# A change to a kernel

A Trainium2 kernel in Tile. Each change is traced through the code before it is run; then its result is given, and at the end why.

## The inputs

From the reference program:

~~~python
D_MODEL = 1024
BATCH = 1
SEQ = 1024
DEPTH = 1
DEC_BATCH = 1
DEC_SEQ = 32
PAST_LEN = 512
CHUNK = 64
HEAD_DIM = 64
ATT_WIDTH = D_MODEL // 2
N_HEADS = ATT_WIDTH // HEAD_DIM
N_KV_HEADS = N_HEADS // 2
GQA_GROUP = N_HEADS // N_KV_HEADS
ROT_DIM = HEAD_DIM // 4
ROPE_THETA = 500000.0
IDX_HEADS = 8
IDX_DIM = 64
TOPK_MAX = 256
RWKV_WIDTH = D_MODEL - ATT_WIDTH
RWKV_HEADS = RWKV_WIDTH // HEAD_DIM
W_LORA = 32
A_LORA = 32
G_LORA = 96
SHIFT_WIDTH = 3 * RWKV_WIDTH + W_LORA + A_LORA + G_LORA
PROJ_WIDTH = N_HEADS * HEAD_DIM + 2 * N_KV_HEADS * HEAD_DIM + IDX_HEADS * IDX_DIM + IDX_DIM + IDX_HEADS + SHIFT_WIDTH
D_FF = 4 * D_MODEL
NORM_EPS = 1e-6
GN_EPS = 64e-5
L2_EPS = 1e-12
kernel_name = 'hybrid_dsa_rwkv7_stream_step'
_drawn_inputs = setup_inputs
def setup_inputs(seed: int = 0) -> dict:
    key = jax.random.key(seed)
    ks = iter(jax.random.split(key, 40))
    def nrm(shape, scale):
        return jax.random.normal(next(ks), shape, jnp.float32) * scale
    L = DEPTH
    return {
        'x_prompt': nrm((BATCH, SEQ, D_MODEL), 1.0),
        'x_sample': nrm((DEC_BATCH, DEC_SEQ, D_MODEL), 1.0),
        'cache_k': nrm((L, DEC_BATCH, PAST_LEN, N_KV_HEADS, HEAD_DIM), 1.0),
        'cache_v': nrm((L, DEC_BATCH, PAST_LEN, N_KV_HEADS, HEAD_DIM), 1.0),
        'cache_kidx': nrm((L, DEC_BATCH, PAST_LEN, IDX_DIM), 1.0),
        'state_wkv': nrm((L, DEC_BATCH, RWKV_HEADS, HEAD_DIM, HEAD_DIM), 0.3),
        'state_shift': nrm((L, DEC_BATCH, 1, SHIFT_WIDTH), 1.0),
        'norm_mix': 1.0 + nrm((L, D_MODEL), 0.02),
        'w_in': nrm((L, D_MODEL, PROJ_WIDTH), D_MODEL ** -0.5),
        'q_gain': 1.0 + nrm((L, HEAD_DIM), 0.02),
        'k_gain': 1.0 + nrm((L, HEAD_DIM), 0.02),
        'kidx_ln_g': 1.0 + nrm((L, IDX_DIM), 0.02),
        'kidx_ln_b': nrm((L, IDX_DIM), 0.02),
        'mu_shift': jax.random.uniform(next(ks), (L, SHIFT_WIDTH), jnp.float32),
        'w0': nrm((L, RWKV_WIDTH), 0.5),
        'w2': nrm((L, W_LORA, RWKV_WIDTH), 0.5 * W_LORA ** -0.5),
        'a0': nrm((L, RWKV_WIDTH), 0.1),
        'a2': nrm((L, A_LORA, RWKV_WIDTH), 0.5 * A_LORA ** -0.5),
        'g2': nrm((L, G_LORA, RWKV_WIDTH), G_LORA ** -0.5),
        'k_k': 0.85 + nrm((L, RWKV_WIDTH), 0.05),
        'k_a': 1.0 + nrm((L, RWKV_WIDTH), 0.05),
        'r_k': nrm((L, RWKV_HEADS, HEAD_DIM), 0.1),
        'ln_x_g': 1.0 + nrm((L, RWKV_WIDTH), 0.02),
        'ln_x_b': nrm((L, RWKV_WIDTH), 0.02),
        'w_out': nrm((L, D_MODEL, D_MODEL), D_MODEL ** -0.5),
        'norm_ffn': 1.0 + nrm((L, D_MODEL), 0.02),
        'w_ff1': nrm((L, D_MODEL, D_FF), D_MODEL ** -0.5),
        'w_ff2': nrm((L, D_FF, D_MODEL), D_FF ** -0.5),
    }
def setup_inputs(seed=0):
    import zlib
    import numpy as np
    out = dict(_drawn_inputs(seed))
    spreads = {}
    factors = {'q_gain': 33.895,
     'kidx_ln_g': 2.737,
     'kidx_ln_b': 3.117,
     'k_k': 25.26,
     'ln_x_g': 7.378,
     'ln_x_b': 7.515,
     'norm_ffn': 3.21}
    for name, (base, spread) in spreads.items():
        noise = np.random.default_rng([zlib.crc32(name.encode()), seed]).standard_normal(out[name].shape)
        drawn = base * np.exp(spread * noise) if base else spread * noise
        out[name] = jnp.asarray(drawn.astype(out[name].dtype))
    for name, factor in factors.items():
        out[name] = (out[name] * factor).astype(out[name].dtype)
    return out
~~~

## The kernel

This version passes the check below. Parts that the changes do not touch are left out, as marked.

~~~python
import numpy as np
T=1056
OUTSHAPES={'y_prompt':(1024,1024),'y_sample':(32,1024),'k_prompt':(1024,256),'v_prompt':(1024,256),'kidx_prompt':(1024,64),
 'wkv_prompt':(8,64,64),'shift_prompt':(1696,),'k_sample':(32,256),'v_sample':(32,256),'kidx_sample':(32,64),'wkv_sample':(8,64,64),'shift_sample':(1696,)}
RAW=['w0','a0','x_prompt','x_sample','cache_k','cache_v','cache_kidx','state_wkv','w_in','w2','a2','g2','w_out','w_ff1','w_ff2']
def rope():
    inv=np.float32(500000.0)**(-np.arange(0,16,2,dtype=np.float32)/np.float32(16))
    pos=np.concatenate([np.arange(1024),512+np.arange(32),np.zeros(96)]).astype(np.float32)
    ang=(pos[:,None]*inv[None,:]).astype(np.float32)
    c=np.cos(ang.astype(np.float64)).astype(np.float32); s=np.sin(ang.astype(np.float64)).astype(np.float32)
    r=np.stack([np.concatenate([c,c],1),np.concatenate([-s,s],1)])
    return np.ascontiguousarray(r.reshape(2,9,128,16).transpose(0,2,1,3))
def gmask():
    s=np.arange(64)
    m=np.zeros((128,128),np.float32)
    m[:64,:64]=s[:,None]<s[None]; m[64:,:64]=m[:64,:64]
    m[:64,64:]=s[:,None]<=s[None]; m[64:,64:]=m[:64,64:]
    return m
def col(v,n=128):
    return np.ascontiguousarray(np.asarray(v).reshape(-1,128).T)
def padc(v):
    o=np.zeros((128,1),np.float32); o[:len(v),0]=v; return o
def shiftcols(v):
    return np.concatenate([padc(v[1536:1600]),padc(v[1600:1696])]+[padc(v[g*512+hp*128:g*512+hp*128+128]) for hp in range(4) for g in range(3)],1)
def pvec(I):
    f=lambda n:I[n][0]
    cols=[col(f('norm_mix')),col(f('norm_ffn')),
          shiftcols(f('mu_shift')),shiftcols(I['state_shift'][0,0,0]),
          col(f('w0')),col(f('a0')),col(f('k_k')),col(f('k_a')),col(f('r_k').reshape(-1)),col(f('ln_x_g')),col(f('ln_x_b'))]
    return np.ascontiguousarray(np.concatenate(cols,1).astype(np.float32))
def pack(I):
    A={n:np.ascontiguousarray(I[n]) for n in RAW}
# ... lines 33 to 39 left out
    A['eye16']=np.tile(np.eye(16,dtype=np.float32).reshape(1,256),(128,1))
# ... lines 41 to 52 left out
AF = mybir.ActivationFunctionType
ALU = mybir.AluOpType
AX = mybir.AxisListType
PSUM = bass.MemoryType.PSUM
DRAM = bass.MemoryType.DRAM
FMAX = 3.4028234663852886e38
BIG = 3.0e38
T = 1056
NT = 9
D = 1024
DEC = -0.5 * float(np.exp(-0.5))
TB = [(0, 352), (352, 352), (704, 352)]
ZB = [(1536, 64), (1600, 96)] + [(g * 512 + hp * 128, 128) for hp in range(4) for g in range(3)]
def rows_of(t):
    return 128 if t < 8 else 32
def keys_of(t):
    return 128 * (t + 1) if t < 8 else 544
class K:
    pass
def runs(o):
    r = []
    for a, n in o:
        if r and r[-1][0] + r[-1][1] == a:
            r[-1] = (r[-1][0], r[-1][1] + n)
        else:
            r.append((a, n))
    return r
def flat(a):
    return a.rearrange("p a b -> p (a b)")
def load_consts(S):
    nc, cp, I = S.nc, S.cp, S.I
    S.ident = cp.tile([128, 128], F32, name="ident")
    S.pv = cp.tile([128, I["pvec"].shape[1]], F32, name="pv")
    S.mhalf = cp.tile([128, 32], F32, name="mhalf")
    nc.gpsimd.memset(S.mhalf, -0.5)
    S.shl = cp.tile([128, 2, 14], F32, name="shl")
def shift_rows(S, rp, ps):
    nc, O = S.nc, S.O
    p = ps.tile([128, 512], F32, name="pr", bufs=PRB)
    nc.tensor.transpose(p[:28, :128], S.shl.rearrange("p a b -> p (a b)"), S.ident)
    so = S.rs.tile([28, 128], F32, name="tmp", bufs=2)
    nc.scalar.copy(so, p[:28, :128])
    for s, o in enumerate((O["shift_prompt"], O["shift_sample"])):
        nc.sync.dma_start(o[0:1536].rearrange("(a b) -> a b", a=12), so[s * 14:s * 14 + 12])
        nc.sync.dma_start(o[1536:1600].rearrange("(a b) -> a b", a=1), so[s * 14 + 12:s * 14 + 13, 0:64])
        nc.sync.dma_start(o[1600:1696].rearrange("(a b) -> a b", a=1), so[s * 14 + 13:s * 14 + 14, 0:96])
def rsqrt_small(S, out, in_, n):
    S.nc.gpsimd.tensor_tensor(out, in_, S.mhalf[:in_.shape[0], :n], op=ALU.pow)
def rms_rows(S, pool, x, xj, gbc, out, r):
    nc = S.nc
    ss = pool.tile([128, 3], F32, name="ss", bufs=2)[:r]
    nc.scalar.activation(xj, x, AF.Square, accum_out=ss[:, 0:1])
    nc.vector.tensor_scalar(ss[:, 1:2], ss[:, 0:1], 1.0 / D, 1e-6, op0=ALU.mult, op1=ALU.add)
    rsqrt_small(S, ss[:, 2:3], ss[:, 1:2], 1)
    nc.vector.scalar_tensor_tensor(out, x, ss[:, 2:3], gbc[:r], op0=ALU.mult, op1=ALU.mult)
def transpose_split(S, ps, tag, xs, hi, lo, t, r):
    nc = S.nc
    for q in range(2):
        pt = ps.tile([128, 4, 128], F32, name=tag, bufs=2)
        for b in range(4):
            f = (q * 4 + b) * 128
            nc.tensor.transpose(pt[:, b, :r], xs[:, f:f + 128], S.ident[:r, :r])
        dst = (slice(None), slice(q * 4, q * 4 + 4), slice(t * 128, t * 128 + r))
        nc.scalar.copy(hi[dst], pt[:, :, :r])
        nc.vector.tensor_tensor(lo[dst], pt[:, :, :r], hi[dst].bitcast(F32), op=ALU.subtract)
def phase_a(S, pwx, pwy, pa, pi, px, xp, ps, late):
    nc, I, O = S.nc, S.I, S.O
    w_in = I["w_in"][0]
    xh = xp.tile([128, 8, T], F32R, name="xh")
    xl = xp.tile([128, 8, T], F32R, name="xl")
    cs = pa.tile([128, NT, 16], F32, name="cs")
    sn = pa.tile([128, NT, 16], F32, name="sn")
    gains = pa.tile([128, 4, 64], F32, name="gains")
    def wprep(tag, o, n, dve=True):
        W = []
        pool, size = {"x": (pwx, 328), "y": (pwy, 512), "z": (late.get("pz"), 128)}[tag]
        for k in range(8):
            raw = pwx.tile([128, 512], F32, name="wraw", bufs=3)
            c = 0
            for a, m in runs(o if isinstance(o, list) else [(o, n)]):
                nc.sync.dma_start(raw[:, c:c + m], w_in[k * 128:(k + 1) * 128, a:a + m])
                c += m
            hi = pool.tile([128, size], F32R, name="wh" + tag, bufs=8)
            lo = pool.tile([128, size], F32R, name="wl" + tag, bufs=8)
            (nc.vector.tensor_copy if dve and k % HIM < HID else nc.scalar.copy)(hi[:, :n], raw[:, :n])
            nc.gpsimd.tensor_tensor(lo[:, :n], raw[:, :n], hi[:, :n].bitcast(F32), op=ALU.subtract)
            W.append((hi, lo))
        return W
    gbc = px.tile([128, D], F32, name="gbc")
    def x_load(t):
        r = rows_of(t)
        x = px.tile([128, D], F32, name="x", bufs=3)[:r]
        nc.sync.dma_start(x, I["x_prompt"][0][t * 128:t * 128 + r] if t < 8 else I["x_sample"][0])
        return x
    def x_tile(t, x):
        r = rows_of(t)
        rms_rows(S, px, x, junk2[:r], gbc, x, r)
        transpose_split(S, ps, "pt", x, xh, xl, t, r)
        if t == 8:
            for i, y in enumerate((xh, xl)):
                nc.gpsimd.tensor_copy(S.xs[:, :, 32 * i:32 * i + 32], y[:, :, 1024:T])
    def proj_tok(z, t, W, n):
        r = rows_of(t)
        acc = ps.tile([128, 512], F32, name="acc", bufs=ACB)
# ... lines 157 to 172 left out
    def rope(z, t, H):
        r = z.shape[0]
        t1 = pa.tile([128, 12, 16], F32, name="rt1", bufs=2)[:r, :H]
        t2 = pa.tile([128, 12, 16], F32, name="rt2", bufs=2)[:r, :H]
        c = cs[:r, t][:, None, :].to_broadcast([r, H, 16])
        s0 = sn[:r, t, 0:8][:, None, :].to_broadcast([r, H, 8])
        s1 = sn[:r, t, 8:16][:, None, :].to_broadcast([r, H, 8])
        nc.gpsimd.tensor_tensor(t1, z[:, :, 0:16], c, op=ALU.mult)
        nc.gpsimd.tensor_tensor(t2[:, :, 0:8], z[:, :, 8:16], s0, op=ALU.mult)
        nc.gpsimd.tensor_tensor(t2[:, :, 8:16], z[:, :, 0:8], s1, op=ALU.mult)
        nc.gpsimd.tensor_tensor(z[:, :, 0:16], t1, t2, op=ALU.add)
    iw = pa.tile([128, NT, 8], F32, name="iw")
    G = S.tk.tile([128, 4096], F32, name="G")
    S.sc, c = {4: G[:, 0:640], 8: G[:, 640:1304]}, 0
    for t in SLS[1]:
        n = 128 * (t + 1)
        S.sc[t] = S.late[:, c:c + n]
        c += n
    for t in (2, 3):
        S.sc[t] = S.tk.tile([128, 128 * (t + 1)], F32, name="AR", bufs=4)
    TK = []
    for SL in SLS:
        X = K()
        TK.append(X)
        X.SL, X.exact = SL, SL is SLS[0]
        for a, d in (("cnt", F32), ("nac", I32), ("cnd", I32), ("cns", F32), ("need", F32)):
            setattr(X, a, S.tk.tile([128, len(SL)], d, name=a + str(len(SL))))
        X.off = S.tk.tile([128, 2, len(SL)], F32, name="off" + str(len(SL)))
    ones = S.tk.tile([128, 1], F32, name="ones")
    nc.gpsimd.memset(ones, 1.0)
    junk, junk2 = [S.tk.tile([128, 1024], BF16, name="AR", bufs=4) for _ in range(2)]
    kiA = pi.tile([128, 1024], F32R, name="kiA")
    kiB = pi.tile([128, 1024], F32R, name="kiB")
    ksA = pi.tile([128, 544], F32R, name="ksA")
    ksB = pi.tile([128, 544], F32R, name="ksB")
    KN = {}
    def key_T(A, B, col, src, r):
        pt = ps.tile([128, 512], F32, name="pt", bufs=2)
        nc.tensor.transpose(pt[:, :r], flat(src), S.ident[:r, :r])
        nc.scalar.copy(A[:, col:col + r], pt[:, :r])
        nc.vector.tensor_tensor(B[:, col:col + r], pt[:, :r], A[:, col:col + r].bitcast(F32), op=ALU.subtract)
    def key_tile(t, W):
        r = rows_of(t)
        z = pa.tile([128, 328], F32, name="za", bufs=2)[:r]
# ... lines 217 to 219 left out
        st = pa.tile([128, 8], F32, name="st", bufs=2)[:r]
        nc.vector.tensor_reduce(st[:, 0:1], ik, AX.X, ALU.add)
        nc.vector.tensor_scalar(st[:, 1:2], st[:, 0:1], 1.0 / 64, None, op0=ALU.mult)
        xc = pa.tile([128, 64], F32, name="xc", bufs=2)[:r]
        nc.vector.tensor_scalar(xc, ik, st[:, 1:2], None, op0=ALU.subtract)
        jk = pa.tile([128, 64], F32, name="jk", bufs=2)[:r]
# ... lines 226 to 228 left out
        kn = pa.tile([128, 64], F32, name="kn", bufs=KNB)[:r]
# ... lines 230 to 235 left out
    def key_turn(t):
        r = rows_of(t)
        k2 = pa.tile([128, 2, 64], F32, name="ck", bufs=2)[:r]
        nc.gpsimd.tensor_copy(k2, KN.pop(t)[:, None, :].to_broadcast([r, 2, 64]))
        if t < 8:
            key_T(kiA, kiB, t * 128, k2, r)
        else:
            key_T(ksA, ksB, 512, k2, r)
    def cache_keys():
        for c in range(4):
            ck = pa.tile([128, 2, 64], F32, name="ck", bufs=2)
            for i in range(2):
                nc.sync.dma_start(ck[:, i], I["cache_kidx"][0, 0, c * 128:(c + 1) * 128])
            key_T(ksA, ksB, c * 128, ck, 128)
    def idx_tile(t, W):
        r = rows_of(t)
        z = pa.tile([128, 512], F32, name="zq", bufs=ZQB)[:r]
        proj_tok(z, t, W, 512)
        rope(z.rearrange("p (h d) -> p h d", h=8), t, 8)
        pt = ps.tile([128, 4, 128], F32, name="pt", bufs=2)
        for b in range(4):
            nc.tensor.transpose(pt[:, b, :r], z[:, b * 128:(b + 1) * 128], S.ident[:r, :r])
        qs = late["pj"].tile([128, 4, 2, 128], F32R, name="qs", bufs=2)
# ... lines 259 to 263 left out
        sc = S.sc[t]
        n = keys_of(t)
        A, B = (ksA, ksB) if t == 8 else (kiA, kiB)
        for h in range(8):
            w = iw[:r, t, h:h + 1]
            rl = late["pj"].tile([128, 1024], F32, name="rl", bufs=2)
            for c0 in range(0, n, 512):
                c1 = min(n, c0 + 512)
                pd = ps.tile([128, 512], F32, name="pd", bufs=6 - ACB)
# ... lines 273 to 280 left out
        if t < 8:
            nc.vector.memset(sc[0:64, n - 64:n], -1e38)
    def count(X, op, get, sc):
        for j, t in enumerate(X.SL):
            r = rows_of(t)
            n = S.sc[t].shape[1]
            jk = junk if X.exact or not hasattr(S, "at") else S.at.tile([128, 1024], BF16, name="junk", bufs=1)
            nc.vector.tensor_scalar(jk[:r, :n], sc[t][:r, :n], get(j, r), None, op0=op, op1=ALU.add,
                                    accum_out=X.cnt[:r, j:j + 1])
    def topk(X):
        cnt, nac, cnd, need, cns = X.cnt, X.nac, X.cnd, X.need, X.cns
        cf = cnd.bitcast(F32)
        def c_of(j, r):
            return cf[:r, j:j + 1]
        count(X, ALU.is_ge, lambda j, r: 0.0, S.sc)
        nc.vector.tensor_scalar(nac, cnt, 256.0, -1.0, op0=ALU.is_lt, op1=ALU.mult)
        nc.vector.tensor_scalar(cnd, nac, 1 << 30, None, op0=ALU.bitwise_xor)
        yield
        for i in range(30, -1, -1):
            if X.exact:
                count(X, ALU.is_lt, c_of, S.sc)
            else:
                for j, t in enumerate(X.SL):
                    r = rows_of(t)
                    n = S.sc[t].shape[1]
                    j2 = junk2 if i > LATE else S.at.tile([128, 1024], BF16, name="junk", bufs=1)
                    nc.scalar.activation(j2[:r, :n], S.sc[t][:r, :n], AF.Sign, bias=c_of(j, r), scale=-1.0,
                                         accum_out=cnt[:r, j:j + 1])
            nc.vector.tensor_tensor(nac, cnt, X.off[:, 0] if X.exact else X.off[:, 1], op=ALU.is_gt)
            nc.vector.scalar_tensor_tensor(cnd, nac, i, cnd, op0=ALU.logical_shift_left, op1=ALU.bitwise_xor)
            if i:
                nc.vector.tensor_scalar(cnd, cnd, 1 << (i - 1), None, op0=ALU.bitwise_xor)
            yield
        nc.vector.tensor_scalar(need, cf, 1.17549435e-38, None, op0=ALU.is_ge)
        nc.vector.scalar_tensor_tensor(need, cf, -1.17549435e-38, need, op0=ALU.is_le, op1=ALU.add)
        nc.vector.tensor_tensor(cf, cf, need, op=ALU.mult)
        if not X.exact:
            count(X, ALU.is_gt, c_of, S.sc)
            for j, t in enumerate(X.SL):
                r = rows_of(t)
                n = S.sc[t].shape[1]
                s = S.sc[t][:r, :n]
                e = S.at.tile([128, 1024], F32, name="s", bufs=XPB)[:r, :n]
                nc.vector.tensor_scalar(e, s, c_of(j, r), BIG, op0=ALU.is_le, op1=ALU.mult)
                nc.vector.tensor_tensor_reduce(out=e, in0=e, in1=s, op0=ALU.add, op1=ALU.min, scale=1.0, scalar=FMAX,
                                               accum_out=cns[:r, j:j + 1])
                yield
            nc.vector.tensor_scalar(need, cnt, 256.0, None, op0=ALU.is_ge)
            nc.vector.tensor_tensor(cns, cns, cf, op=ALU.subtract)
            nc.vector.tensor_tensor(cns, cns, need, op=ALU.mult)
            nc.vector.tensor_tensor(cf, cns, cf, op=ALU.add)
        nc.vector.tensor_scalar(cns, cf, -1.0, None, op0=ALU.mult)
        for j, t in enumerate(X.SL):
# ... lines 334 to 336 left out
            cum = (S.eq[j % 2] if X.exact else S.at.tile([128, 1024], F32, name="s", bufs=XPB))[:r, :g.shape[1]]
# ... lines 338 to 347 left out
    def norm_tile(t, W, H, gain, dst):
        r = rows_of(t)
        n = H * 64
        z = pa.tile([128, 512], F32, name="zq", bufs=ZQB)[:r, :n]
        proj_tok(z, t, W, n)
        qk = z.rearrange("p (h d) -> p h d", h=H)
        sq = pa.tile([128, 8, 64], F32, name="sq", bufs=1)[:r, :H]
        nc.scalar.square(sq, qk)
        st = pa.tile([128, 2, 8], F32, name="stq", bufs=2)[:r, :, :H]
# ... lines 357 to 363 left out
    def zs_block(i, W, o_, pool, mu1):
        zc, m = ZB[i]
        zm = pool.tile([128, T], F32, name="zm", bufs=ZMB)[:m]
        tm = pool.tile([128, T], F32, name="tm", bufs=ZMB)[:m]
        mu = S.pv[:m, 16 + i:17 + i]
        nc.gpsimd.memset(tm[:, 0:1], 0.0)
        for b, (o, n) in enumerate(TB):
            acc = ps.tile([128, 512], F32, name="acc", bufs=ACB)
# ... lines 372 to 380 left out
            with S.tc.high_priority(EVP) if i in EVI else nullcontext():
                if b == 2:
                    nc.scalar.copy(S.shl[:m, :, zc // 128 + (zc == 1600)], acc[:m, 319:352:32])
                if b in ZMD:
                    nc.vector.tensor_scalar(zm[:, o:o + n], acc[:m, :n], mu1[:m, i:i + 1], None, op0=ALU.mult)
# ... lines 386 to 390 left out
        nc.sync.dma_start(S.zsd[zc:zc + m], zm)
    tk = [topk(X) for X in TK]
    def main():
        pend = [x_load(0)]
        nc.sync.dma_start(gbc, I["norms"][0:1].partition_broadcast(128))
        nc.sync.dma_start(S.ident, I["ident"])
        pend.append(x_load(1))
        nc.vector.memset(S.sc[8][:, 544:664], FMAX)
        for X in TK:
            nc.gpsimd.memset(X.cnt, 0.0)
            nc.gpsimd.memset(X.cns, 0.0)
            for j, t in enumerate(X.SL):
                n = S.sc[t].shape[1]
                for i in range(2):
                    nc.gpsimd.memset(X.off[:, i, j:j + 1], float(n - 256 - 256 * i))
# ... lines 406 to 435 left out
    def step(n):
        calls[0] += 1
        for i, g in enumerate(tk):
            m = min(n if i == 0 else calls[0] % 2, left[i])
            left[i] -= m
            for _ in range(m):
                next(g)
    mu1 = pwx.tile([128, 14], F32, name="mu1")
    def main2():
        nc.gpsimd.memset(S.shl, 0.0)
        nc.gpsimd.tensor_scalar(mu1, S.pv[:, 16:30], -1.0, 1.0, op0=ALU.mult, op1=ALU.add)
        W = late["W"]
# ... lines 448 to 452 left out
        for t in range(NT):
            norm_tile(t, Wn, 8, 0, S.qd[t * 128:t * 128 + rows_of(t)])
            if t == 8:
                S.mb[7] = S.mp.tile([128, 1024], BF16, name="mb7")
            step(STEP)
    gs = [("x", [0]), ("y", [2, 5, 8, 11]), ("x", [3, 6]), ("y", [9, 12]), ("x", [4, 7]), ("z", [10]), ("x", [13, 1])]
    def cols(j):
        o = [(1608 + ZB[i][0], ZB[i][1]) for i in gs[j][1]]
        return o, sum(n for _, n in o)
    def main3(pool, j0, j1):
        for j in range(j0, j1):
            W = late["W"]
# ... lines 465 to 479 left out
    def masks():
        for _ in tk[0]:
            pass
        return tk[1]
    return main, main2, main3, masks
PAR = (slice(0, 64), slice(64, 128))
def rwkv_setup(S):
    nc, I = S.nc, S.I
    S.gm = S.rs.tile([128, 128], F32, name="gm")
    nc.sync.dma_start(S.gm, I["gmask"])
    S.bones = S.rs.tile([128, 2], F32, name="bones")
    nc.sync.dma_start(S.bones, I["bones"])
    bone2 = S.rs.tile([128, 128], F32, name="tmp", bufs=2)
    nc.sync.dma_start(bone2, I["bone2"])
    S.cen = S.rs.tile([128, 128], F32, name="cen")
    nc.vector.scalar_tensor_tensor(S.cen, bone2, -1.0 / 64, S.ident, op0=ALU.mult, op1=ALU.add)
    S.lm = S.rs.tile([128, 34], F32, name="lm")
    nc.sync.dma_start(S.lm, I["lanes"])
    S.ones = S.rs.tile([128, 64], F32, name="ones")
    nc.gpsimd.memset(S.ones, 1.0)
    S.hv = S.rs.tile([128, 4, 4], F32, name="hv")
# ... lines 501 to 503 left out
    S.g2 = S.rs.tile([96, 512], F32, name="g2")
    nc.sync.dma_start(S.g2, I["g2"][0])
    w = S.rs.tile([32, 2, 512], F32, name="tmp", bufs=2)
    nc.sync.dma_start(w[:, 0], I["w2"][0])
    nc.sync.dma_start(w[:, 1], I["a2"][0])
    S.w3 = S.rs.tile([96, 2, 512], F32R, name="w3")
# ... lines 510 to 512 left out
def eng(S, name, u):
    return S.nc.gpsimd if name in (POOLU0 if u == 0 else POOLU) else S.nc.vector
def rwkv_front(S, u, U, B):
# ... lines 516 to 518 left out
    U.n, U.NC, U.w, U.t0, U.u = n, NC, w, t0, u
    U.done = U.tokens = 0
    wr = S.rs.tile([32, 2, 256], F32, name="tmp", bufs=2)[:, :, :n]
    nc.sync.dma_start(wr[:, 0], S.zsd[1536:1568, t0:t0 + n])
    nc.sync.dma_start(wr[:, 1], S.zsd[1568:1600, t0:t0 + n])
    k_ = S.rs.tile([128, 4, 256], F32, name="k", bufs=1)
    def load(g, z):
        nc.sync.dma_start(z[:, :, :n], S.zsd[g * 512:g * 512 + 512, t0:t0 + n].rearrange("(h p) t -> p h t", p=128))
    load(1, k_)
    nc.scalar.activation(wr[:, 0], wr[:, 0], AF.Tanh)
    wa = S.rs.tile([96, 2, 256], F32R, name="wa", bufs=1)[:, :, :n]
# ... lines 530 to 533 left out
    def tmp():
        return S.rs.tile([128, 4, 256], F32, name="tmp", bufs=2)[:, :, :n]
    def lora(i, out):
        for g in range(2):
            p = S.ps.tile([128, 2, 256], F32, name=S.pr[0], bufs=S.pr[1])
            for h in range(2):
                hp = 2 * g + h
                nc.tensor.matmul(p[:, h, :n], S.w3[:, i, hp * 128:hp * 128 + 128], wa[:, i], start=True, stop=True)
            for h in range(2):
                hp = 2 * g + h
                nc.scalar.activation(out[:, hp], p[:, h, :n], AF.Tanh, scale=0.5, bias=S.hv[:, 2 + i, hp:hp + 1])
    sq = tmp()
    for hp in range(4):
# ... lines 547 to 552 left out
    tha = S.rf.tile([128, 4, 256], F32, name="tha", bufs=1)[:, :, :n]
    lora(1, tha)
    yield
    D1 = S.rf.tile([128, 4, 4, 65], F32, name="D1", bufs=1)[:, :, :NC, :w + 1]
    nc.gpsimd.memset(D1[:, :, :, 0], 0.0)
    for hp in range(4):
# ... lines 559 to 562 left out
    U.stage = 1
    r_ = S.rs.tile([128, 4, 256], F32, name="r", bufs=1)
    load(0, r_)
    r = r_[:, :, :n]
    kk = S.rf.tile([128, 4, 256], F32, name="kk", bufs=1)[:, :, :n]
# ... lines 568 to 571 left out
    Ep = S.rf.tile([128, 4, 4, 65], F32, name="Ep", bufs=1)[:, :, :NC, :w + 1]
# ... lines 573 to 575 left out
    U.PC = S.rs.tile([128, 4, 4], F32, name="PC", bufs=3)
    nc.gpsimd.tensor_copy(U.PC[:, :NC].rearrange("p c h -> p h c"), Ep[:, :, :, w])
    f = tmp()
    for hp in range(4):
# ... lines 580 to 586 left out
    KB = S.P[U.i % 2].tile([128, 4, 4, 2, 64], F32, name="KB", bufs=1)
    U.KB = KB
    if w < 64:
        nc.gpsimd.memset(KB[:, 0, :, :, w:64], 0.0)
    def chunked(dst, a, E, e):
        e.tensor_tensor(dst, a, E, op=ALU.mult)
    def by_chunk(a):
        return a.rearrange("p h (c t) -> p h c t", t=w)
    for par in range(2):
# ... lines 596 to 599 left out
    for hp in range(4):
        nc.vector.scalar_tensor_tensor(rk[:, hp], r[:, hp], S.pv[:, 60 + hp:61 + hp], k[:, hp], op0=ALU.mult, op1=ALU.mult)
    U.bst = head_stat(S, S.ps, rk, n, "bst")
    U.stage = 2
    yield
    U.AR = []
    U.G = S.G[U.i % 2]
    for c in range(NC):
        while B and B.done <= c:
            yield
        AR = S.P[U.i % 2].tile([128, 4, 2, 64], F32, name="AR", bufs=4)
# ... lines 611 to 615 left out
        p = [S.ps.tile([128, 4, 128], F32, name=S.pr[0], bufs=S.pr[1]) for _ in range(2)]
        for hp in range(4):
            for par in range(2):
                nc.tensor.matmul(p[par][:, hp], KB[PAR[par], c, hp].rearrange("p a b -> p (a b)"),
                                 AR[PAR[par], hp].rearrange("p a b -> p (a b)"), start=True, stop=True)
        for par in range(2):
            nc.vector.tensor_tensor(U.G[:, par, c], p[par], S.gm[:, None, :].to_broadcast([128, 4, 128]), op=ALU.mult)
# ... lines 623 to 625 left out
    U.finish = lane_inverse(S, U, nc.vector if u in DINV else nc.gpsimd)
    S.fronts += 1
    yield
def rwkv_prelude(S, rp, U):
    nc = S.nc
    n, t0 = U.n, U.t0
    U.v = v = rp.tile([128, 4, 256], F32, name="v", bufs=2)[:, :, :n]
    nc.sync.dma_start(v, S.zsd[1024:1536, t0:t0 + n].rearrange("(h p) t -> p h t", p=128))
    U.zg = zg = rp.tile([96, 256], F32, name="zg", bufs=2)
    nc.sync.dma_start(zg[:, :n], S.zsd[1600:1696, t0:t0 + n])
    nc.scalar.activation(zg[:, :n], zg[:, :n], AF.Tanh, scale=0.5)
    nc.vector.tensor_scalar(zg[:, :n], zg[:, :n], 0.5, 0.5, op0=ALU.mult, op1=ALU.add)
def rwkv_tokens(S, rp, ps, U, c):
    nc, w = S.nc, U.w
    KBs = rp.tile([128, 2, 4, 64], F32, name="KBs", bufs=TOKB)
    VU = rp.tile([128, 2, 4, 64], F32, name="VU", bufs=TOKB)
    if w < 64:
        nc.gpsimd.memset(VU, 0.0)
    for par in range(2):
        p = ps.tile([128, 4, 64], F32, name=TOKP[0], bufs=TOKP[1])
        for hp in range(4):
            nc.tensor.transpose(p[:, hp], U.KB[PAR[par], c, hp].rearrange("p a b -> p (a b)"), S.ident[PAR[par], PAR[par]])
        nc.scalar.copy(KBs[:, par], p)
    p = ps.tile([64, 4, 2, 64], F32, name=TOKP[0], bufs=TOKP[1])
    for hp in range(4):
        nc.tensor.transpose(p[:w, hp].rearrange("p a b -> p (a b)"), U.v[:, hp, c * w:c * w + w], S.ident)
    for par in range(2):
        nc.scalar.copy(VU[par * 64:par * 64 + w, par], p[:w, :, par])
    U.tokens = c + 1
    return KBs, VU
def rwkv_join(S, ps, U):
    nc = S.nc
    X1 = U.X1.rearrange("p (c h) t -> p c h t", c=4)
    def pc():
        return ps.tile([128, 512], F32, name="pr", bufs=PRB).rearrange("p (a b c) -> p a b c", a=4, b=4)
    p = pc()
    for cc in range(4):
        for hp in range(4):
            for par, b in ((0, 64), (1, 0)):
                nc.tensor.matmul(p[b + 32:b + 64, cc, hp], U.G[b:b + 32, par, cc, hp, 32:64], X1[b:b + 32, cc, hp],
                                 start=True, stop=True)
    for par, b in ((0, 64), (1, 0)):
        nc.scalar.copy(X1[b + 32:b + 64], p[b + 32:b + 64])
    p = pc()
    for cc in range(4):
        for hp in range(4):
# ... lines 672 to 674 left out
    for par, b in ((0, 64), (1, 0)):
        nc.scalar.copy(U.G[b:b + 32, par, :, :, 32:64], p[b:b + 32])
def head_stat(S, ps, sq, n, name="rn"):
    nc = S.nc
    nt = (n + 127) // 128
    r = min(n, 128)
    p = ps.tile([128, 2, 4, 2], F32, name=S.pr[0], bufs=S.pr[1])
    for t in range(nt):
        for hp in range(4):
            nc.tensor.matmul(p[:r, t, hp], sq[:, hp, t * 128:t * 128 + r], S.bones, start=True, stop=True)
    rn = S.rs.tile([128, 16], F32, name=name, bufs=3)[:r, :nt * 8]
    nc.vector.tensor_copy(rn, p[:r, :nt].rearrange("p a b c -> p (a b c)"))
    return rn
def head_bcast(S, ps, rn, n):
    nc = S.nc
    r, nt = rn.shape[0], rn.shape[1] // 8
    x = S.rs.tile([128, 2, 4, 128], F32, name="tmp", bufs=2)[:r, :nt]
    nc.scalar.copy(x.rearrange("p a b (c d) -> p (a b c) d", c=2), rn[:, :, None].to_broadcast([r, nt * 8, 64]))
    for g in range(2):
        p = ps.tile([128, 2, 256], F32, name=S.pr[0], bufs=S.pr[1])
        for h in range(2):
            for t in range(nt):
                nc.tensor.transpose(p[:, h, t * 128:t * 128 + r], x[:, t, 2 * g + h], S.ident[:r, :r])
        yield g, p[:, :, :n]
def lane_inverse(S, U, eng):
    nc = S.nc
    t0 = S.rf2.tile([128, 1024], F32, name="L", bufs=1)
    t1 = S.rf2.tile([128, 1024], F32, name="Yl", bufs=1)
    tm = S.rf2.tile([128, 64], F32, name="tl", bufs=1)
    G = U.G
    def v(t, o, m, w):
        return t[:, o:o + m * w].rearrange("p (a b) -> p a b", a=m)
# ... lines 707 to 710 left out
    def part(par, p, b):
        return G[p:p + 32, par, :, :, 32 * b:32 * b + 32].rearrange("p c h t -> p (c h) t")
# ... lines 713 to 727 left out
    def finish():
        def pj():
            return S.ps.tile([128, 16, 32], F32, name=S.pr[0], bufs=S.pr[1])
# ... lines 731 to 745 left out
        if U.w == 64:
            U.X1 = S.P[0].tile([128, 16, 32], F32, name="X1", bufs=1)
# ... lines 748 to 751 left out
def rwkv_back(S, rp, ps, U, state):
    nc, I, O = S.nc, S.I, S.O
    n, NC, w, u = U.n, U.NC, U.w, U.u
    G, AR = U.G, U.AR
    y = rp.tile([128, 4, 4, 64], F32, name="y", bufs=YB)
    def pc():
        return ps.tile([128, 512], F32, name="pc", bufs=1)
    def quarter(p):
        return p[:, 0:256].rearrange("p (a b) -> p a b", a=4)
# ... lines 761 to 765 left out
    if u == 4:
        st = rp.tile([128, 4, 64], F32, name="st", bufs=3)
        si = S.rs.tile([64, 8, 64], F32, name="tmp", bufs=2)
        nc.sync.dma_start(si, I["state_wkv"][0, 0].rearrange("h v k -> v h k"))
        p = quarter(pc())
        for hp in range(4):
            nc.tensor.transpose(p[:, hp], si[:, 2 * hp:2 * hp + 2].rearrange("p a b -> p (a b)"), S.ident[0:64, 0:64])
        nc.scalar.copy(st, p)
    for c in range(NC):
        KBs, VU = tok[c]
# ... lines 776 to 778 left out
        for hp, par in pairs:
            a, b = PAR[par], PAR[1 - par]
            nc.tensor.matmul(pR[b, hp], G[a, par, c, hp, 0:64], VU[a, par, hp], start=(hp == 0), stop=(first and hp == 3))
        if not first:
            for hp, par in pairs:
                a, b = PAR[par], PAR[1 - par]
                nc.tensor.matmul(pR[b, hp], AR[c][a, hp, 0], st[a, hp], start=False, stop=(hp == 3))
        rh = rp.tile([128, 4, 64], F32, name="rh", bufs=2)
# ... lines 787 to 789 left out
        for hp in range(4):
            for par in range(2):
                b = PAR[1 - par]
                nc.tensor.matmul(pU[b, hp], G[b, par, c, hp, 0:64], rh[b, hp], start=True, stop=True)
        nc.vector.tensor_copy(VU[64:128, 0], pU[64:128])
        nc.scalar.copy(VU[0:64, 1], pU[0:64])
        yield
        pS = quarter(pc())
        for hp in range(4):
            for par in range(2):
                nc.tensor.matmul(pS[PAR[par], hp], KBs[:, par, hp], VU[:, par, hp], start=True, stop=True)
        sn = rp.tile([128, 4, 64], F32, name="st", bufs=3)
        pcb = U.PC[:, c][:, :, None].to_broadcast([128, 4, 64])
        if first:
            nc.vector.tensor_tensor(sn, pS, pcb, op=ALU.mult)
        else:
            nc.vector.tensor_tensor(sn, pS, st, op=ALU.add)
            nc.vector.tensor_tensor(sn, sn, pcb, op=ALU.mult)
        yield
        pY = quarter(ps.tile([128, 512], F32, name="pr", bufs=PRB))
        for hp, par in pairs:
            nc.tensor.matmul(pY[PAR[par], hp], VU[:, par, hp], G[:, par, c, hp, 64:128], start=(hp == 0), stop=(first and hp == 3))
        if not first:
            for hp, par in pairs:
                a = PAR[par]
                nc.tensor.matmul(pY[a, hp], st[a, hp], AR[c][a, hp, 1], start=False, stop=(hp == 3))
        nc.scalar.copy(y[:, :, c], pY)
        st = sn
        U.done = c + 1
# ... lines 819 to 827 left out
    U.done = 4
    state["st"] = st
    if u >= 3:
        p = pc()[0:64].rearrange("p (a b c) -> p a b c", a=2, b=4)
        p2 = ps.tile([128, 512], F32, name="pr", bufs=PRB)[0:64].rearrange("p (a b c) -> p a b c", a=2, b=4)
        for hp in range(4):
            nc.tensor.transpose(p[:, 0, hp], st[0:64, hp], S.ident[0:64, 0:64])
        for hp in range(4):
            nc.tensor.transpose(p2[:, 1, hp], st[64:128, hp], S.ident[64:128, 64:128])
        so = S.rs.tile([64, 4, 2, 64], F32, name="tmp", bufs=2)
# ... lines 838 to 843 left out
    U.y = y
    yield
def rwkv_norm(S, rp, ps, U):
# ... lines 847 to 851 left out
    sq = S.rs.tile([128, 4, 256], F32, name="tmp", bufs=2)[:, :, :n]
    for g in range(2):
        p = ps.tile([128, 2, 256], F32, name="pr", bufs=PRB)[:, :, :n]
# ... lines 855 to 869 left out
    for g in range(2):
        p = ps.tile([128, 2, 256], F32, name="pr", bufs=PRB)[:, :, :n]
# ... lines 872 to 877 left out
YB = 2
JOFF = 1000
def rwkv_all(S, order):
    state = {"st": None}
    S.units = units = [K() for _ in order]
    fronts = []
    for i, U in enumerate(units):
        U.i, U.stage, U.tok = i, 0, []
        U.next = units[i + 1] if i + 1 < len(units) else None
        fronts.append(rwkv_front(S, order[i], U, units[i - 2] if i > 1 else None))
    def ahead(i):
        for _ in fronts[i]:
            if units[i].stage == 2 and i + 1 < len(order) and PRE and i >= PREI:
                break
            yield
        else:
            return
        yield
        for _ in range(PRE):
            next(fronts[i + 1])
            yield
        yield from fronts[i]
    def norm(i):
        if i >= 0:
            yield from rwkv_norm(S, S.P[0], S.ps, units[i])
        if 0 <= i + 2 < len(order):
            rwkv_prelude(S, S.P[0], units[i + 2])
    def first():
        U = units[0]
# ... lines 907 to 913 left out
        U.begun = True
# ... lines 915 to 918 left out
    for i in range(-2, len(order) + 1):
        gens = []
        B = front = None
        if i > 0:
            back = rwkv_back(S, S.P[0], S.ps, units[i], state) if i < len(order) else None
        if i >= -1:
            gens.append(norm(i - 1))
            if back:
                B = units[max(i, 0)]
# ... lines 928 to 938 left out
def attn_load(S, j, samp):
# ... lines 940 to 942 left out
    for which in "kv":
        if samp:
            x = S.at.tile([128, 5, 64], F32, name=which + "s", bufs=1)
            nc.sync.dma_start(x[:, 0:4], I["cache_" + which][0, 0, :, j].rearrange("(t p) d -> p t d", p=128))
            nc.sync.dma_start(x[0:32, 4], O[which + "_sample"][:, cs])
        else:
            x = S.rs.tile([128, 8, 64], F32, name=which + "p", bufs=1)
# ... lines 950 to 952 left out
def attn_all(S, ap, ps):
# ... lines 954 to 956 left out
    J, W = {}, {}
    def prep(j, samp):
        nt, n, sx = (5, 544, "s") if samp else (8, 1024, "p")
        kt, vt = S.kv.pop((j, samp), None) or attn_load(S, j, samp)
        A, B = [ap.tile([128, 1024], F32R, name=x, bufs=1)[:, :n] for x in ("K", "Kl")]
        for t0 in range(0, nt, 4):
            t1 = min(nt, t0 + 4)
            p = ps.tile([128, 512], F32, name="ptr", bufs=PTB)
            r = 32 if t0 == 4 and samp else 128
            k2 = ap.tile([128, 4, 2, 64], F32, name="k2", bufs=1)
# ... lines 967 to 974 left out
    def query(k):
# ... lines 976 to 981 left out
        w.m = ap.tile([128, 8], F32, name="m", bufs=3)[:r]
        q = ap.tile([128, 128], F32, name="q", bufs=2)[:r]
        nc.sync.dma_start(q, S.qd[t * 128:t * 128 + r, j * 128:j * 128 + 128])
        p = ps.tile([128, 512], F32, name="ptr", bufs=PTB)[0:64, 0:256]
        for h in range(2):
            nc.tensor.transpose(p[:, h * 128:h * 128 + r], q[:, h * 64:h * 64 + 64], S.ident[:r, :r])
        w.Q = X = ap.tile([128, 2, 128], F32R, name="Q", bufs=2)
# ... lines 989 to 991 left out
    def scores(k, h):
        j, t = items[k]
        w = W[k]
        r, n, X = w.r, w.n, w.Q
        A, _, B = J[j, t == 8]
        w.s[h] = s = ap.tile([128, 1024], F32, name="s", bufs=XPB)[:r, :n]
        m = w.m[:, h * 3:h * 3 + 2]
        for i, c0 in enumerate(range(0, n, 512)):
            c1 = min(n, c0 + 512)
            pd = ps.tile([128, 512], F32, name="pd", bufs=PDB)[:r, :c1 - c0]
# ... lines 1002 to 1007 left out
        S.pace = v.ins, a.ins
    def inverse_sums(k):
        w = W[k]
        nc.vector.reciprocal(w.m[:, 6:8], w.m[:, 6:8])
        w.x = ap.tile([128, 2, 64], F32, name="x", bufs=2)[:w.r]
        nc.gpsimd.tensor_copy(w.x, w.m[:, 6:8][:, :, None].to_broadcast([w.r, 2, 64]))
    def turn(k, g):
# ... lines 1015 to 1017 left out
        p = ps.tile([128, 2, 2, 128], F32, name="ptr", bufs=PTB)
        hi = ap.tile([128, 2, 2, 128], F32, name="ph", bufs=PH)
# ... lines 1020 to 1026 left out
    def product(k, g, nk, x, hi):
# ... lines 1028 to 1030 left out
        if g == 0:
            w.pb = ps.tile([128, 512], F32, name="po", bufs=1)
            w.po = w.pb[:, 0:r]
        po = w.po
        V = J[j, t == 8][1]
# ... lines 1036 to 1043 left out
        t1 = ap.tile([128, 128], F32, name="t1", bufs=2)[:, :r]
# ... lines 1045 to 1048 left out
    def begin(k):
        j, t = items[k]
        if t == 8 or (j, t) in turned:
            prep(j, t == 8)
        query(k)
        yield
        for h in range(2):
            scores(k, h)
            yield
        inverse_sums(k)
        yield
    N = len(items)
# ... lines 1061 to 1078 left out
def split_w(S, raw, hi, lo, i):
    nc = S.nc
    nc.scalar.copy(hi, raw)
    (nc.vector if i % 2 else nc.gpsimd).tensor_tensor(lo, raw, hi.bitcast(F32), op=ALU.subtract)
WORD = (6, 7, 0, 1, 2, 3, 4, 5)
SLOT = ("k", "r", "w3", "tha", "kk", "L", "Yl", "D1", "Ep")
def slot(S, i, dt):
    return (S.rs if i < 3 else S.rf2 if SLOT[i] in ("L", "Yl") else S.rf).tile([128, D], dt, name=SLOT[i], bufs=1)
def load_w_out(S):
    S.wraw = {}
    for i, k in enumerate(WORD):
        S.wraw[k] = raw = slot(S, i, F32)
        S.nc.sync.dma_start(raw, S.I["w_out"][0, k * 128:k * 128 + 128])
def split_w_out(S):
    S.wout = {}
    g = S.P[1].tile([128, 4, D], F32R, name="G")
    b = S.P[1].tile([128, 2, D], F32R, name="KB")
    for i, k in enumerate(WORD):
# ... lines 1097 to 1099 left out
        else:
            hi = [S.P[1].tile([128, 512], F32R, name="AR", bufs=4) for _ in range(2)]
# ... lines 1102 to 1107 left out
        S.wout[k] = hi, lo
def project(S, t, x, o, of, tag):
    nc, I, ps = S.nc, S.I, S.ps
# ... lines 1111 to 1124 left out
    for g in range(2):
        acc = ps.tile([128, 512], F32, name=tag, bufs=2)
# ... lines 1127 to 1143 left out
def project_early(S, rp, tiles):
    o2 = rp.tile([128, 2, 2, 8, 128], F32R, name="G")
    x2 = rp.tile([128, 2, D], F32, name="KB", bufs=1)
    for i, t in enumerate(tiles):
        project(S, t, x2[:, i % 2], o2[:, i % 2], lambda: rp.tile([128, 4, 128], F32, name="AR", bufs=4), "pr")
        yield
def phase_c(S, pools, ps):
    nc, tc, I, O = S.nc, S.tc, S.I, S.O
    with tc.tile_pool(name="hn", bufs=1) as hp_, tc.tile_pool(name="w1", bufs=1) as w1p:
        def load_w1(p, n, f, i):
            raw = p.tile([128, 8, 128], F32, name="w1r", bufs=n)
            nc.sync.dma_start(raw, I["w_ff1"][0, :, f:f + 128].rearrange("(k p) f -> p k f", p=128))
            hi = p.tile([128, 8, 128], F32R, name="w1h", bufs=n)
            lo = p.tile([128, 8, 128], F32R, name="w1l", bufs=n)
            split_w(S, raw, hi, lo, i)
            return hi, lo
        hh = hp_.tile([128, 8, T], F32R, name="hh")
        hl = hp_.tile([128, 8, T], F32R, name="hl")
        with tc.tile_pool(name="wg", bufs=1) as wg, tc.tile_pool(name="wp", bufs=1) as wp:
            gbc = wg.tile([128, D], F32, name="gbc")
            of = lambda: wp.tile([128, 4, 128], F32, name="of", bufs=2)
            for t in CORD:
                r = rows_of(t)
                o = None if t in EARLYT else wp.tile([128, 2, 8, 128], F32R, name="o2", bufs=2)
                x = wp.tile([128, D], F32, name="xr", bufs=2)[:r]
# ... lines 1169 to 1174 left out
                xj = S.rs.tile([128, D], F32, name="tmp", bufs=2)[:r]
# ... lines 1176 to 1180 left out
        with tc.tile_pool(name="ff", bufs=1) as fp:
            ya = fp.tile([128, 8, T], F32, name="ya")
            NE = 8
            for e in range(NE):
                H2 = []
                for b in range(4):
                    f0 = (e * 4 + b) * 128
                    w1h, w1l = W1.pop() if W1 else load_w1(fp, 2, f0, b)
                    h2h = fp.tile([128, T], F32R, name="h2h", bufs=5)
                    h2l = fp.tile([128, T], F32R, name="h2l", bufs=5)
                    H2.append((h2h, h2l))
                    for o, n in TB:
                        acc = ps.tile([128, 512], F32, name="pd", bufs=PDB)[:, :n]
# ... lines 1194 to 1198 left out
                        rl = fp.tile([128, 352], F32, name="rl", bufs=3)[:, :n]
# ... lines 1200 to 1203 left out
                for m_ in range(8):
                    c = slice(m_ * 128, m_ * 128 + 128)
                    raw = fp.tile([128, 4, 128], F32, name="w2r", bufs=2)
                    nc.sync.dma_start(raw, I["w_ff2"][0, e * 512:e * 512 + 512, c].rearrange("(k p) f -> p k f", p=128))
                    w2h = fp.tile([128, 4, 128], F32R, name="w2h", bufs=3)
                    w2l = fp.tile([128, 4, 128], F32R, name="w2l", bufs=3)
                    split_w(S, raw, w2h, w2l, m_)
                    for o, n in TB:
                        acc = ps.tile([128, 512], F32, name=("pr", "po", "pr", "pc")[o // 352 + m_ & 3], bufs=2 if o // 352 + m_ & 1 == 0 else 1)[:, :n]
# ... lines 1213 to 1223 left out
                    if e == NE - 1:
                        for t0, nt in ((0, 4), (4, 4), (8, 1)):
                            r = rows_of(t0)
                            h = fp.tile([r, nt, 128], F32, name="hres%d" % r, bufs=HRB)
                            nc.scalar.dma_start(h, S.hd[t0 * 128:t0 * 128 + nt * r, c].rearrange("(t p) f -> p t f", p=r))
                            pt = ps.tile([128, 4, 128], F32, name="ptr", bufs=PTB)[:r, :nt]
# ... lines 1230 to 1234 left out
STEP = 1
PREI = 0
F0 = 200
F1 = 0
HRB = 4
EVP = 300
EVI = (13, 1)
PRP = 0
EARLYT = (0, 1, 2)
CORD = (3, 0, 4, 1, 5, 2, 8, 7, 6)
TOKP = ("pr", 2)
TOKN = 1
PRB = 2
PDB = 2
PTB = 2
PRE = 2
EARLYF = 3
MA = 8
ATT0 = 0
BOFF = 300
TOKB = 3
FOFF = 0
EARLY = 0
POOLU0 = ('k','tha','KB0')
POOLU = ('tha',)
RORD = (0, 1, 2, 3, 4)
RAT = 1
XPB = 3
DINV = ()
EARLIER, LATER = (8, 0, 1, 2, 3, 4), (5, 7, 6)
PASSES = ((0, EARLIER), (1, EARLIER), (2, EARLIER + LATER), (3, EARLIER + LATER), (0, LATER), (1, LATER))
LATE = 15
PACE = 5
ZQB = 3
ACB = 2
HIM = 2
HID = 0
ZMD = ()
PHM = 2
PHD = (1,)
ZMB = 2
EI = 5
SLS = ((2,3,4,8),(5,6,7))
IDXO = (2,3,4,5,8,6,7)
PH = 4
AHEAD = 6
LAG = 3
WBT = 3
CKT = 6
LAGT = 3
KNB = 5
OFF = 0
def body(tc, I, O, dbg=None):
    nc = tc.nc
    S = K()
    S.nc, S.tc, S.I, S.O, S.dbg = nc, tc, I, O, dbg or {}
    pool = lambda **kw: tc.tile_pool(bufs=1, **kw)
    with pool(name="const") as cp, pool(name="dram", space=DRAM) as dp:
        S.cp, S.dp = cp, dp
        load_consts(S)
        S.qd = dp.tile([T, 512], F32, name="qd")
        S.zsd = dp.tile([1696, T], F32, name="zsd")
        S.od = dp.tile([1024, T], F32, name="od")
        S.hd = dp.tile([T, 1024], F32, name="hd")
        def opened(name, side="left"):
            p = pool(name=name, side=side)
            return p, p.__enter__()
        def close(*ps):
            for p in ps:
                p.__exit__(None, None, None)
        mask, S.mp = opened("mask")
        mp = S.mp
        S.mb = {t: mp.tile([rows_of(t), keys_of(t)], BF16, name=f"mb{t}") for t in range(NT) if t != 7}
        S.xs = mp.tile([128, 8, 64], F32R, name="mb7")
        S.late = mp.tile([128, sum(128 * (t + 1) for t in SLS[1])], F32, name="late")
        p1a, S.tk = opened("p1a", "right")
        with pool(name="xnt") as xp, pool(name="psA", space=PSUM) as ps:
# ... lines 1312 to 1325 left out
            eq = te.tile([128, 2, 1024], F32, name="KB")
# ... lines 1327 to 1349 left out
        rb, rp = opened("rb")
        at, S.at = opened("at")
        rf2, S.rf2 = opened("rf2", "right")
        psb = pool(name="psB", space=PSUM)
        S.ps = ps = psb.__enter__()
        S.pr = ("pr", PRB)
        class P1:
            def tile(self, shape, dt, name, bufs=1):
                return (te if name == "KB" else S.tk).tile(shape, dt, name=name, bufs=bufs)
        S.P = [rp, P1()]
        S.G = [rp.tile([128, 2, 4, 4, 128], F32, name="G")]
# ... lines 1361 to 1366 left out
        S.G.append(S.tk.tile([128, 2, 4, 4, 128], F32, name="G"))
# ... lines 1368 to 1393 left out
SHAPES = [(1, 1024, 1024), (1, 32, 1024), (1, 1, 1024, 4, 64), (1, 1, 1024, 4, 64), (1, 1, 1024, 64),
          (1, 1, 8, 64, 64), (1, 1, 1, 1696), (1, 1, 32, 4, 64), (1, 1, 32, 4, 64), (1, 1, 32, 64),
          (1, 1, 8, 64, 64), (1, 1, 1, 1696)]
def kernel(**inputs):
# ... lines 1398 to 1402 left out
    for n, a in ins.items():
        arrays[f"in_{n}_dram"] = a
        I[n] = nc.dram_tensor(f"in_{n}_dram", a.shape, mybir.dt.from_np(a.dtype), kind="ExternalInput").ap()
    for i, (n, s) in enumerate(OUTSHAPES.items()):
        O[n] = nc.dram_tensor(f"out_{i}_dram", s, F32, kind="ExternalOutput").ap()
# ... lines 1408 to 1412 left out
~~~

## The check

Each version is built for the chip and then run in the instruction-level simulator with its race detector on. The run must end, and the outputs must be finite and agree with the reference within bounds. A version can fail by a data race, a semaphore race, a deadlock, NaN or inf, wrong values, a read of memory that it has not written, or a refusal by the build. The simulator fills memory that was never written with NaN and refuses most reads of bytes that still belong to an earlier tile. Tile gives a tile its slot at its first write; tiles of one tag take their slots in the order in which the code first writes them, while other ready work may be reordered; a deadlock over slots is found when the kernel is built.

## Change 1, to the kernel above

~~~diff
--- before.py
+++ after.py
@@ -197,7 +197,7 @@
         X.SL, X.exact = SL, SL is SLS[0]
         for a, d in (("cnt", F32), ("nac", I32), ("cnd", I32), ("cns", F32), ("need", F32)):
             setattr(X, a, S.tk.tile([128, len(SL)], d, name=a + str(len(SL))))
-        X.off = S.tk.tile([128, 2, len(SL)], F32, name="off" + str(len(SL)))
+        X.off = S.tk.tile([128, len(SL)], F32, name="off" + str(len(SL)))
     ones = S.tk.tile([128, 1], F32, name="ones")
     nc.gpsimd.memset(ones, 1.0)
     junk, junk2 = [S.tk.tile([128, 1024], BF16, name="AR", bufs=4) for _ in range(2)]
@@ -298,7 +298,11 @@
         yield
         for i in range(30, -1, -1):
             if X.exact:
-                count(X, ALU.is_lt, c_of, S.sc)
+                count(X, ALU.is_ge, c_of, S.sc)
+                nc.vector.tensor_scalar(nac, cnt, 255.5, float(1 << i), op0=ALU.is_lt, op1=ALU.mult)
+                nc.vector.scalar_tensor_tensor(cnd, nac, (1 << i) >> 1, cnd, op0=ALU.bitwise_xor, op1=ALU.bitwise_xor)
+                yield
+                continue
             else:
                 for j, t in enumerate(X.SL):
                     r = rows_of(t)
@@ -306,7 +310,7 @@
                     j2 = junk2 if i > LATE else S.at.tile([128, 1024], BF16, name="junk", bufs=1)
                     nc.scalar.activation(j2[:r, :n], S.sc[t][:r, :n], AF.Sign, bias=c_of(j, r), scale=-1.0,
                                          accum_out=cnt[:r, j:j + 1])
-            nc.vector.tensor_tensor(nac, cnt, X.off[:, 0] if X.exact else X.off[:, 1], op=ALU.is_gt)
+            nc.vector.tensor_tensor(nac, cnt, X.off, op=ALU.is_gt)
             nc.vector.scalar_tensor_tensor(cnd, nac, i, cnd, op0=ALU.logical_shift_left, op1=ALU.bitwise_xor)
             if i:
                 nc.vector.tensor_scalar(cnd, cnd, 1 << (i - 1), None, op0=ALU.bitwise_xor)
@@ -397,12 +401,11 @@
         pend.append(x_load(1))
         nc.vector.memset(S.sc[8][:, 544:664], FMAX)
         for X in TK:
-            nc.gpsimd.memset(X.cnt, 0.0)
+            nc.gpsimd.memset(X.cnt, 255.75 if X.exact else 0.0)
             nc.gpsimd.memset(X.cns, 0.0)
             for j, t in enumerate(X.SL):
                 n = S.sc[t].shape[1]
-                for i in range(2):
-                    nc.gpsimd.memset(X.off[:, i, j:j + 1], float(n - 256 - 256 * i))
+                nc.gpsimd.memset(X.off[:, j:j + 1], float(n - 512))
         Wa = wprep("x", [(1536, 72), (768, 256)], 328, False)
         nc.sync.dma_start(cs, I["rope"][0])
         nc.sync.dma_start(sn, I["rope"][1])
@@ -637,15 +640,14 @@
     nc.vector.tensor_scalar(zg[:, :n], zg[:, :n], 0.5, 0.5, op0=ALU.mult, op1=ALU.add)
 def rwkv_tokens(S, rp, ps, U, c):
     nc, w = S.nc, U.w
-    KBs = rp.tile([128, 2, 4, 64], F32, name="KBs", bufs=TOKB)
+    KBs = rp.tile([128, 4, 2, 64], F32, name="KBs", bufs=TOKB)
     VU = rp.tile([128, 2, 4, 64], F32, name="VU", bufs=TOKB)
     if w < 64:
         nc.gpsimd.memset(VU, 0.0)
-    for par in range(2):
-        p = ps.tile([128, 4, 64], F32, name=TOKP[0], bufs=TOKP[1])
-        for hp in range(4):
-            nc.tensor.transpose(p[:, hp], U.KB[PAR[par], c, hp].rearrange("p a b -> p (a b)"), S.ident[PAR[par], PAR[par]])
-        nc.scalar.copy(KBs[:, par], p)
+    p = ps.tile([128, 4, 2, 64], F32, name=TOKP[0], bufs=TOKP[1])
+    for hp in range(4):
+        nc.tensor.transpose(p[:, hp].rearrange("p a b -> p (a b)"), U.KB[:, c, hp].rearrange("p a b -> p (a b)"), S.ident)
+    nc.scalar.copy(KBs, p)
     p = ps.tile([64, 4, 2, 64], F32, name=TOKP[0], bufs=TOKP[1])
     for hp in range(4):
         nc.tensor.transpose(p[:w, hp].rearrange("p a b -> p (a b)"), U.v[:, hp, c * w:c * w + w], S.ident)
@@ -797,7 +799,7 @@
         pS = quarter(pc())
         for hp in range(4):
             for par in range(2):
-                nc.tensor.matmul(pS[PAR[par], hp], KBs[:, par, hp], VU[:, par, hp], start=True, stop=True)
+                nc.tensor.matmul(pS[PAR[par], hp], KBs[:, hp, par], VU[:, par, hp], start=True, stop=True)
         sn = rp.tile([128, 4, 64], F32, name="st", bufs=3)
         pcb = U.PC[:, c][:, :, None].to_broadcast([128, 4, 64])
         if first:
~~~

### Trace

1. The diff, hunk by hunk.
 - `X.off` shrinks from `[128, 2, len(SL)]` to `[128, len(SL)]` in pool `S.tk`, same name.
 - The exact branch of `topk` counts with `is_ge` instead of `is_lt`, writes `nac` (I32) as 0 or 2^i, updates `cnd` in one double-xor instruction, then yields and continues.
 - The shared line for the other group reads `X.off` rather than `X.off[:, 1]`.
 - `main` sets `X.cnt` of the exact group to 255.75, and writes one `off` value per column, `n - 512`.
 - `rwkv_tokens`: `KBs` goes from `[128, 2, 4, 64]` to `[128, 4, 2, 64]`. Eight 64-row transposes into two PSUM tiles become four 128-row transposes into one tile of tag `pr`, with one copy out.
 - `rwkv_back`: the `pS` matmul reads `KBs[:, hp, par]`.

2. `X.off`. Its printed writer is `nc.gpsimd.memset(X.off[:, j:j + 1], float(n - 512))`, once per column j. With three columns for (5,6,7) and four for (2,3,4,8), every column over all 128 partitions is covered. The old value for i=1 was n-256-256 = n-512, so the other group compares with the same number. The read `nc.vector.tensor_tensor(nac, cnt, X.off, op=ALU.is_gt)` has shapes [128,3] for output and both inputs. For the exact group the tile is written and, in printed lines, no longer read, because `continue` skips the compare. Nothing is missing a writer.

3. Is the new bit decision the old one? Before, `nac` was 1 when the count of values below c exceeded n-256. Counts below and at-or-above c add up to n for non-NaN data, so that means at-or-above < 256, which for integers is the same as < 255.5. For t=2, n=384: 129 below c is 255 at or above, and both tests reject; 128 below is 256, and both keep. The tile for t=8 has n=664 from `G[:, 640:1304]`, with threshold 408 before and 256 now, equivalent again; the FMAX columns 544:664 count as at-or-above in both forms.

4. The bit arithmetic by hand. The start is unchanged: `cnd` = 0x40000000, or 0xBFFFFFFF when fewer than 256 values are at least 0.
 - i=30, reject: old, `nac`=1, shifted 30, xored, then xor 1<<29. New, `nac` = 2^30, xor (1<<30)>>1 = 2^29, xor `cnd`. Both flip bits 30 and 29.
 - i=30, keep: old flips bit 29 only; new has 0 xor 2^29 xor `cnd`. Same.
 - i=15, reject: bits 15 and 14 flip in both.
 - i=0: the old `if i:` skipped the pre-set; the new immediate is 1>>1 = 0, so only `nac`, 0 or 1, is applied.
 The negative branch uses the same flips, so it matches too. The number of yields stays one per i, so the `left` and `step` accounting sees the same 31 trips.

5. Could a NaN candidate separate the two compares? An all-false `is_lt` keeps a bit, while an all-false `is_ge` rejects it. A positive candidate with all exponent bits set requires bits 30 to 24 to be kept, so at least 256 scores at enormous magnitude; t=8 has only 120 FMAX entries. On the negative side the printed memset puts -1e38 in 64 columns for rows 0 to 63, leaving 384-64 = 320 unmasked columns for t=2, so 256 ordinary scores set the threshold. No NaN candidate is reached with scores of ordinary size.

6. What happens in rows 32 to 127 of the t=8 column, which no count writes, since `accum_out=X.cnt[:r, j:j + 1]` has r=32? Previously 0 stayed there: first test gave -1, and each later `is_gt` 408 was false, hence always keep. Now 255.75 stays: 255.75 < 256 gives -1 at the start, and 255.75 < 255.5 is false, so again keep. `cnd` runs 0xBFFFFFFF, 0x9FFFFFFF, and on to 0x80000000, finite on every trip, so `nc.vector.tensor_tensor(cf, cf, need, op=ALU.mult)` over all 128 rows sees no NaN. With 0 left in place the new form would have taken every reject, ending at 0xFFFFFFFF; the 255.75 prevents that.

7. Operand legality and exactness. `tensor_scalar(nac, cnt, 255.5, float(1 << i), ...)` computes 0 or a power of two up to 2^30 in fp32, which is exact, and 2^30 fits int32. The skill page on DVE scalar operands says bitwise ops pass raw 32-bit lanes and the immediate is then a raw pattern. The double xor has I32 operands and an integer immediate, the same instruction kind, dtypes and kind of immediate as the retained line `scalar_tensor_tensor(cnd, nac, i, cnd, op0=ALU.logical_shift_left, op1=ALU.bitwise_xor)`. Large integer xor immediates occur in `tensor_scalar(cnd, nac, 1 << 30, ...)`. An in-place `cnd` at identical addresses is also in the retained line. The VectorE chain count, `nac`, `cnd`, next count is read-after-write on one engine; these are tile accesses, and Tile generates the waits. The remaining doubt is how the builder encodes a xor immediate in this instruction, which no line contradicts.

8. Does anything after the loop need the old contents of `cnt`? In printed lines the exact group goes from `need` and `cf` to `cns = -cf`; the reads of `cnt` lie under `if not X.exact`. Lines 334-336 and 338-347 are left out and are not guessed at.

9. The merged transpose. `KB` is `[128, 4, 4, 2, 64]`, so `U.KB[:, c, hp]` flattened is [128, 128], and `S.ident` is [128, 128]. Output row (a b), column q holds `KB` of partition q. With q = par*64+k, writing into `p[:, hp]` of shape [2, 64] puts par first and k second. Old `KBs[:, par, hp]` held the transpose of partitions par*64 to par*64+63, so new `KBs[:, hp, par]` holds the same 128×64 block. For hp=3, par=1 that is columns 448 to 511, in bounds.

10. Do the wider transposes read bytes that were unwritten? The old pair read partitions 0-63 and 64-127 of every (a b), so the union is identical. For w<64, `KB[:, 0, :, :, w:64]` is zeroed on all partitions, and u=4 has a token chunk of 32 (one chunk c=0). The writing lines 596-599 are left out, but both halves were consumed before.

11. PSUM. `p` is 4*2*64*4 = 2048 bytes, exactly one bank as the PSUM page gives it. Each transpose output is 512 bytes, nothing accumulates, and a later transpose that clears bits does not clear data. The single `nc.scalar.copy(KBs, p)` follows all four through Tile's dependencies, so a PE write cannot meet the ACT read in that bank. Tag `pr` with 2 slots now receives two tiles per call instead of three, each drained by copies within the function; no tile is held across a wait on another.

12. The consumer: `matmul(pS[PAR[par], hp], KBs[:, hp, par], VU[:, par, hp], ...)` has stationary [128, 64], moving [128, 64], output 64 partitions. `KBs` keeps 2048 bytes per partition and `bufs=TOKB`. Parts of `rwkv_back` are left out; the only printed reader of `KBs` was changed along with its layout.

13. Weighing. The search update matches bit for bit, the stale rows are steered by 255.75, and the layout change has its matching reader. The riskiest new access is the double-xor with a large immediate, closed by the retained integer-immediate xor lines; next is the full-width transpose, closed by the `[:, hp, par]` read. The forecast is that the version passes, with wrong values through an unseen reader of `cnt` or `KBs` as the main residual.

Verdict before the run: it passes the check (chance of passing: 88 in 100).

### Result

The version passed the check. It also gave the right result on a Trainium2 chip.

## Why change 1 passed

A near version produced NaN or inf:

~~~text
NonfiniteError: cnd4_118 has 96 nan elements, 18.75%
~~~

From that version to this one:

~~~diff
--- before.py
+++ after.py
@@ -300,5 +300,5 @@
             if X.exact:
                 count(X, ALU.is_ge, c_of, S.sc)
-                nc.vector.tensor_scalar(nac, cnt, 256.0, float(1 << i), op0=ALU.is_lt, op1=ALU.mult)
+                nc.vector.tensor_scalar(nac, cnt, 255.5, float(1 << i), op0=ALU.is_lt, op1=ALU.mult)
                 nc.vector.scalar_tensor_tensor(cnd, nac, (1 << i) >> 1, cnd, op0=ALU.bitwise_xor, op1=ALU.bitwise_xor)
                 yield
@@ -402,5 +402,5 @@
         nc.vector.memset(S.sc[8][:, 544:664], FMAX)
         for X in TK:
-            nc.gpsimd.memset(X.cnt, 0.0)
+            nc.gpsimd.memset(X.cnt, 255.75 if X.exact else 0.0)
             nc.gpsimd.memset(X.cns, 0.0)
             for j, t in enumerate(X.SL):
~~~

The deciding rule is in the code. `accum_out=X.cnt[:r, j:j + 1]` writes only r rows, and `rows_of(8)` is 32. Rows 32 to 127 of the t=8 column therefore keep whatever `main` put there, while `cnd` is updated over all 128 rows.

In the near version that value is 0.0, so `is_lt` 256.0 rejects on every trip. From 0xBFFFFFFF the trips give 0xDFFFFFFF, 0xEFFFFFFF and so on. After i=23 the word is 0xFFBFFFFF, an all-ones exponent with a nonzero mantissa: NaN. The message fits exactly: `cnd4` is the four-tile group, 128 × 4 = 512 elements, and 96 stale rows are 18.75%.

The passing version needs both altered lines. 255.75 is below the initial test's 256.0, so the start is still 0xBFFFFFFF. It is not below 255.5, so every trip keeps and the word falls to 0x80000000, which is finite. Keeping 256.0 would still reject 255.75. Integer counts decide alike at 255.5 and 256.0, so real rows do not change.

The old kernel was protected by `is_gt` against 408 for this column: a stale 0 always meant keep.

The `KBs` relayout holds because its printed reader became `KBs[:, hp, par]`.

The trace in hindsight. The forecast was right. Step 6 decided it: it found the unwritten rows 32 to 127, followed 255.75 through both thresholds to 0x80000000, and said that a 0 there would take every reject and end at 0xFFFFFFFF. Recounted, that holds, and the word is already NaN after i=23, matching the near version's 96 elements. Step 10 rested on left-out lines: the writers of `KB`, and the w and chunk count of u=4. Steps 8 and 12 likewise could not be sure that they saw every reader of `cnt` and `KBs`. The pass in the simulator, and the right result on the chip, settle these doubts and the xor immediate of step 7.

To carry over. When a counting search's compare is inverted, follow the rows that the count never writes: check that their initial value still steers every trip to a finite candidate, under both the first threshold and the loop's.
